# A change to a kernel

A Trainium2 kernel in raw Bass. Each change is traced through the code before it is run; then its result is given, and at the end why.

## The inputs

From the reference program:

~~~python
D_MODEL = 1024
BATCH = 1
SEQ = 512
DEPTH = 1
MIX_WIDTH = D_MODEL
POOL_WIDTH = D_MODEL // 4
POOL_WINDOWS = (2, 4, 8, 16)
POOL_GROUP = POOL_WIDTH // len(POOL_WINDOWS)
HEAD_DIM = 64
ATTN_WIDTH = MIX_WIDTH - POOL_WIDTH
N_HEADS = ATTN_WIDTH // HEAD_DIM
DILATED_CONFIGS = ((128, 1), (512, 4), (2048, 16))
BLOCK = 128
ROPE_THETA = 10000.0
IN_WIDTH = POOL_WIDTH + 3 * ATTN_WIDTH
_FF_RAW = -(-8 * D_MODEL // 3)
D_FF = ((_FF_RAW + 255) // 256) * 256
EPS = 1e-6
DEPTH_2 = 2
CHUNK = 64
N_MIXERS = 2
RET_HEADS = 4
RET_QK_DIM = 256
RET_V_DIM = 512
RET_IN = 2 * RET_HEADS * RET_QK_DIM + 2 * RET_HEADS * RET_V_DIM
SB_HEADS = 16
SB_HEAD_DIM = D_MODEL // SB_HEADS
SB_QBLOCK = 128
FFN_HIDDEN = -(-(8 * D_MODEL) // (3 * 256)) * 256
N_RET = (DEPTH_2 + 1) // 2
N_SB = DEPTH_2 // 2
_drawn_inputs = setup_inputs
def setup_inputs(seed=0):
    out = dict(first_inputs(seed))
    for name, value in second_inputs(seed + 1).items():
        if name != "x":
            out[name + "_2"] = value
    return out
def setup_inputs(seed=0):
    import zlib
    import numpy as np
    out = dict(_drawn_inputs(seed))
    spreads = {}
    factors = {'mix_norm_2': 3.348,
     'ffn_norm_2': 4.622,
     'ret_out_norm_2': 7.667,
     'sb_q_norm_2': 99.496,
     'sb_k_norm_2': 99.315}
    for name, (base, spread) in spreads.items():
        noise = np.random.default_rng([zlib.crc32(name.encode()), seed]).standard_normal(out[name].shape)
        drawn = base * np.exp(spread * noise) if base else spread * noise
        out[name] = __import__('jax').numpy.asarray(drawn.astype(out[name].dtype))
    for name, factor in factors.items():
        out[name] = (out[name] * factor).astype(out[name].dtype)
    return out
~~~

## The kernel

This version passes the check below. Parts that the changes do not touch are left out, as marked.

~~~python
from contextlib import ExitStack
import numpy as np
import concourse.bass as bass
from concourse import mybir
P = 128
T = 512
D = 1024
DC = D // P
FF = 2816
FC = FF // P
HALF = FC // 2
POOL_TILES = 2
# ... lines 13 to 27 left out
U_RET = U_DOWN1 + 2 * DC
RET_UNITS = 2 * RET_QT + 2 * RET_VT
U_RETO = U_RET + RET_H * RET_UNITS
# ... lines 31 to 37 left out
STRETCHES = [(U_DOWN1, DC, False), (2 * DC, HALF, True), (U_DOWN2 - U_RET, DC, False), (2 * DC, HALF, True),
# ... lines 39 to 53 left out
class Unit:
    def __init__(self, first, i=0, step=0):
        assert step % 2 == 0
        self.s = first % 2
        self.m = i * (step // 2) + first // 2 if step else first // 2
        self.first = first
    def __add__(self, n):
        u = Unit(self.first + n)
        u.m = self.m + ((self.first + n) // 2 - self.first // 2)
        return u
    @property
    def index(self):
        return self.m * 2 + self.s
class Steps:
    def __init__(self, eng, sem):
        self.eng, self.sem, self.base, self.n, self.start = eng, sem, 0, 0, 0
    def at(self, index, per, but=0):
# ... lines 71 to 75 left out
    def done(self, ins):
        ins.then_inc(self.sem, 1)
        self.n += 1
    def wait(self, back=0):
        self.eng.wait_ge(self.sem, self.base + self.n - back)
def build(nc, ins, out_t):
    ctx = ExitStack()
    with ctx:
# ... lines 84 to 87 left out
        def sem(name):
            return ctx.enter_context(nc.semaphore(name))
# ... lines 90 to 99 left out
        ACC = sb("ACC", [P, T])
        SQ = scratch([(f"SQ{s}", [P, T]) for s in range(2)])
# ... lines 102 to 106 left out
        MEAN = sb("MEAN", [P, P])
# ... lines 108 to 123 left out
        BACK = {U_FFN1 + 1: 4, U_FFN1 + 2: 4, U_RET + 1: 4}
# ... lines 125 to 130 left out
        def back(u):
            return BACK.get(u.index, 2) if isinstance(u.m, int) else 2
# ... lines 133 to 158 left out
        MASK, V3, SQ3 = ACC, SQ[0], SQ[1]
        TRI32, HEADMEAN32 = ZS[:, 0, 0:2 * P], ZS[:, 0, 2 * P:3 * P]
        CONSTS = [(IDENT[:], "ident"), (MEAN[:], "mean"), (BIAS[:], "bias"), (CS1[:], "cos1"), (SN1[:], "sin1"),
                  (INV[:], "inv_counts"), (WPOOL[:], "w_pool")]
        N_CONST = len(CONSTS)
        SUMS = {1: 1, 3: 2, 5: 3, 6: 4, 7: 5}
        MEANS = {0: 1, 2: 2, 4: 3, 5: 4, 6: 5, 7: 6}
        POOL_DONE = (2, 5)
        PAIR_DONE = (1, 3, 4, 6, 7, 8)
        POOL_SUMS = {1: (0, 1), 2: (1, 1), 3: (1, 4)}
        POOL_ENDS = {1: 0, 3: 1}
        B = [ctx.enter_context(nc.psum_tensor(f"B{n}", [P, T], F32)) for n in range(8)]
        s_raw = [sem(f"raw_landed{s}") for s in range(2)]
        s_hi = sem("weights_hi")
        s_lo = sem("weights_lo")
        s_hi_used = sem("weights_hi_used")
        s_unit = sem("unit_done")
        s_warm = sem("warm_up_zeroed")
        s_x_in = [sem(f"x_landed{c}") for c in range(DC)]
        s_first = sem("first_half_weights_landed")
        s_second = sem("rest_of_first_weights_landed")
        s_third = sem("rest_of_second_weights_landed")
        s_first_hi = sem("first_half_weights_hi")
        s_first_lo = sem("first_half_weights_lo")
        s_gains = sem("gains_landed")
        s_const = sem("constants_landed")
        s_squared = sem("squared")
        s_sq_used = sem("square_added")
        s_zeroed = sem("sum_zeroed")
        s_sum_hi = sem("sum_hi")
        s_sum_lo = sem("sum_lo")
        s_mean_r = sem("mean_matrix_rounded")
        s_mean = sem("mean_ready")
        s_root = sem("root_ready")
        s_rb = sem("rnorm_ready")
        s_h_hi = sem("input_hi")
        s_h = sem("input_ready")
# ... lines 196 to 202 stand in the diff
        f_x = sem("first_half_updated")
        f_h_hi = sem("first_half_input_hi")
        f_h = sem("first_half_input_ready")
        s_f = sem("tile_scaled")
        s_x_new = sem("x_updated")
        s_out = sem("output_stored")
        s_gate = sem("gate_scaled")
        s_silu = sem("silu_done")
        s_up = sem("up_scaled")
        s_hidden = sem("hidden_done")
        s_m_hi = sem("mixed_hi")
        s_m = sem("mixed_ready")
        s_dve = sem("vector_steps")
        s_act = sem("scalar_steps")
        def gain(base, c):
            return GAINS[:, bass.ds(c + base, 1)]
        def wait_unit(eng, u):
            eng.wait_ge(s_unit, u.index + 1)
        def split_hi(act, u, chunks):
            if not chunks:
                return
            raw, wh, _ = place(u, chunks)
            act.wait_ge(s_raw[u.s], u.m * 16 + 16)
            if isinstance(u.m, int) and u.index in OWN:
                act.wait_ge(s_unit, OWN_FREE[u.index])
            elif not (isinstance(u.m, int) and u.index < 2):
                act.wait_ge(s_hi_used, u.index + 1 - back(u))
            if isinstance(u.m, int) and u.index == 4:
                act.wait_ge(s_lo, 3)
            act.copy(wh, raw).then_inc(s_hi, 1)
        def use_unit(pe, u, bank, chunks, xh, xl, k0=0, start=True, stop=True, before=None):
            if before is not None:
                start_unit(pe, u, bank, chunks, xh, xl, before, k0, start)
                finish_unit(pe, u, bank, chunks, xh, xl, before, k0, stop)
                return
            high_part(pe, u, bank, chunks, xh, xl, k0, start)
            low_part(pe, u, bank, chunks, xh, k0, stop)
        def high_part(pe, u, bank, chunks, xh, xl, k0=0, start=True, halfway=None, at=DC // 2):
# ... lines 241 to 248 left out
        def low_part(pe, u, bank, chunks, xh, k0=0, stop=True):
# ... lines 250 to 254 left out
            mm.then_inc(s_unit, 1)
        def start_unit(pe, u, bank, chunks, xh, xl, before, k0=0, start=True):
# ... lines 257 to 267 left out
        def some_chunks(pe, u, bank, which, xh, xl, before, weights=None):
# ... lines 269 to 277 left out
        def finish_unit(pe, u, bank, chunks, xh, xl, before, k0=0, stop=True, weights=None):
# ... lines 279 to 282 left out
            pe.matmul(bank, wl[:, c, :], xh[:, k0 + c, :], start=False, stop=stop).then_inc(s_unit, 1)
        BY_HALVES = 4
        FIRST, SECOND = slice(0, T // 2), slice(T // 2, T)
# ... lines 286 to 368 left out
        def _(sp):
            def load_unit(u, source, chunks):
                if isinstance(u.m, int) and (u.index in OWN or u.index in BACK):
                    sp.wait_ge(s_raw[u.s], u.m * 16)
                if not (isinstance(u.m, int) and (u.index < 2 or u.index in OWN)):
                    sp.wait_ge(s_lo, u.index + 1 - back(u))
# ... lines 375 to 377 left out
            for count, chunks, large in STRETCHES:
# ... lines 379 to 414 left out
                if first == U_RET:
# ... lines 416 to 425 left out
                    load_unit(Unit(U_LAST + 1), stream[at[large] + U_LAST + 1 - U_SB], chunks)
                    start = (U_LAST - U_SB) // 2 + 1
                if start < count // 2:
                    with sp.Fori(start, count // 2) as i:
                        for n in range(2):
                            load_unit(Unit(first + n, i, 2), stream[i * 2 + (at[large] + n)], chunks)
                first += count
                at[large] += count
            for c in range(DC):
                sp.wait_ge(s_taken, 8 * 5 + c + 1)
                sp.dma_start(out_t[:, c, :], X[:, c, :]).then_inc(s_out, 16)
            sp.wait_ge(s_out, 16 * DC)
        @block.gpsimd
        def _(pool):
            def split_lo(u, chunks):
                raw, wh, wl = place(u, chunks)
                pool.wait_ge(s_hi, u.index + 1)
                if not (isinstance(u.m, int) and (u.index < 2 or u.index in OWN)):
                    pool.wait_ge(s_unit, u.index + 1 - back(u))
                pool.tensor_tensor(wl, raw, wh.bitcast(F32), ALU.subtract).then_inc(s_lo, 1)
            pool.memset(RB[:], 0.0).then_inc(s_warm, 1)
            pool.memset(UP[:], 0.0).then_inc(a_zero, 1)
            pool.memset(WA[:], 0.0).then_inc(a_zero, 1)
            pool.memset(WB[:], 0.0).then_inc(a_zero, 1)
            first = 0
            cuts = [(U_OUT1 + 6, DC), (U_FFN1 + 4 - U_OUT1 - 6, DC), (U_DOWN1 - U_FFN1 - 4, DC), (14, HALF), (2, HALF), (6, DC)]
            stretches = cuts + [(STRETCHES[2][0] - 6, DC), (U_SB - U_DOWN2, HALF), (2, DC), (U_LAST - U_SB - 2, DC),
                                (U_DOWN3 - U_LAST, DC), (U_END - U_DOWN3, HALF)]
            for count, chunks in stretches:
                start = 0
                if first == 0:
                    pool.wait_ge(s_h, DC)
                    split_lo(Unit(1), chunks)
                    pool.wait_ge(s_sq_used, DC)
                    for n in range(2, 6):
                        split_lo(Unit(n), chunks)
# ... lines 462 to 468 stand in the diff
                            pool.wait_ge(s_lo, Unit(U_RET + 4).index)
                        split_lo(Unit(first + n), chunks)
                    start = count // 2
                if first == U_SB + 2:
                    pool.wait_ge(b_sql, 1)
                    split_lo(Unit(U_SB + 2), chunks)
                    pool.wait_ge(b_qk, 2)
                    split_lo(Unit(U_SB + 3), chunks)
                    start = 1
                if first == U_LAST:
                    pool.wait_ge(s_hi, Unit(U_LAST).index + 1)
                    pool.wait_ge(b_z, 8 * PAIRS3)
                    pool.wait_ge(b_lo, 2 * PAIRS3)
                    pool.tensor_tensor(WL4[:], RAW4[:], WH4[:].bitcast(F32), ALU.subtract).then_inc(s_lo, 1)
                    split_lo(Unit(U_LAST + 1), chunks)
                    start = 1
                if start < count // 2:
                    with pool.Fori(start, count // 2) as i:
                        for n in range(2):
                            split_lo(Unit(first + n, i, 2), chunks)
                first += count
        @block.tensor
        def _(pe):
            def mean_of_sum(n):
                if n == 0:
                    pe.wait_ge(s_sq_used, DC)
                    pe.matmul(B[7][:], MEAN[:], ACC[:], start=True, stop=True).then_inc(s_mean, 1)
                    return
                pe.wait_ge(s_mean_r, 1)
                pe.wait_ge(s_sum_lo, MEANS[n] - 1)
                pe.matmul(B[7][:], MEANR[:], ACCH[:], start=True, stop=False)
                pe.matmul(B[7][:], MEANR[:], ACCL[:], start=False, stop=True).then_inc(s_mean, 1)
            def ready_h(which):
# ... lines 502 to 508 stand in the diff
                    pe.wait_ge(s_lo, u.index + 1)
                    for c in range(chunks):
                        for out, half in outs:
                            pe.matmul(out, wh[:, c, :], xh[:, c, half], start=(c == 0), stop=False)
                            mm = pe.matmul(out, wh[:, c, :], xl[:, c, half], start=False, stop=False)
                        if c == chunks - 1:
                            mm.then_inc(s_hi_used, 1)
                        for out, half in outs:
                            mm = pe.matmul(out, wl[:, c, :], xh[:, c, half], start=False, stop=False)
                    mm.then_inc(s_unit, 1)
                k0, u = chunks * (len(units) - 1), units[-1]
                _, wh, wl = place(u, chunks)
                pe.wait_ge(s_hi, u.index + 1)
                pe.wait_ge(s_lo, u.index + 1)
                out, half = outs[0]
                for c in range(chunks):
                    pe.matmul(out, wh[:, c, :], xh[:, k0 + c, half], start=(k0 + c == 0), stop=False)
# ... lines 526 to 538 stand in the diff
                for c in range(chunks):
# ... lines 540 to 547 stand in the diff
                pe.wait_ge(s_lo, Unit(u0 + 2).index + 1)
                def chunk(c, half, ready_hi, ready, first=False):
                    ready_hi()
                    for bank, wh, wl in units:
                        pe.matmul(bank[:, half], wh[:, c, :], HH[:, c, half], start=first, stop=False)
                        pe.matmul(bank[:, half], wl[:, c, :], HH[:, c, half], start=False, stop=False)
                    if first:
                        second_mean(n, mean)
                    ready()
                    for bank, wh, wl in units:
                        pe.matmul(bank[:, half], wh[:, c, :], HL[:, c, half], start=False, stop=False)
                for c in range(BY_HALVES):
                    chunk(c, FIRST, lambda: pe.wait_ge(f_h_hi, c + 1), lambda: pe.wait_ge(f_h, c + 1), first=(c == 0))
                for c in range(DC - 2):
                    chunk(c, SECOND if c < BY_HALVES else slice(0, T), lambda: pe.wait_ge(s_h_hi, 8 * which + c + 1),
                          lambda: pe.wait_ge(s_h, 8 * which + c + 1))
                pe.wait_ge(s_h, 8 * which + DC - 1)
                for bank, wh, _ in units:
                    pe.matmul(bank[:], wh[:, DC - 2, :], HH[:, DC - 2, :], start=False, stop=False)
                    pe.matmul(bank[:], wh[:, DC - 2, :], HL[:, DC - 2, :], start=False, stop=False)
                pe.wait_ge(s_h, 8 * which + DC)
                for bank, wh, _ in units:
                    pe.matmul(bank[:], wh[:, DC - 1, :], HH[:, DC - 1, :], start=False, stop=False)
                    pe.matmul(bank[:], wh[:, DC - 1, :], HL[:, DC - 1, :], start=False, stop=False).then_inc(s_hi_used, 1)
                for bank, _, wl in units:
                    pe.matmul(bank[:], wl[:, DC - 2, :], HH[:, DC - 2, :], start=False, stop=False)
                    pe.matmul(bank[:], wl[:, DC - 1, :], HH[:, DC - 1, :], start=False, stop=True).then_inc(s_unit, 1)
            def ffn(f, u0, before, n=None):
                def pair(i, before=None):
                    if before is None:
                        pe.wait_ge(s_gate, i + FC * f)
                    use_unit(pe, Unit(u0, i, 2), B[0][:], DC, HH, HL, before=before)
                    if before is not None and n is not None:
                        mean_of_sum(n)
                    if before is None:
                        pe.wait_ge(s_up, i + FC * f)
                    use_unit(pe, Unit(u0 + 1, i, 2), B[1][:], DC, HH, HL)
# ... lines 585 to 598 left out
            def outputs(o, u0, per, chunks, xh, xl, before, started=0, halves=None):
                def two(i, before=None, back=1):
                    for b in range(2):
                        if before is None:
                            pe.wait_ge(s_taken, i * 2 + (8 * o + b - back))
# ... lines 604 to 609 left out
                if started > 2:
                    use_unit(pe, Unit(u0 + 3), B[6][:], chunks, xh, xl)
                    two(2, back=3)
# ... lines 613 to 742 left out
            def first_unit(u, bank):
# ... lines 744 to 756 left out
                mm.then_inc(s_unit, 1)
# ... lines 758 to 771 left out
            def head_mean(h):
                if isinstance(h, int):
                    pe.wait_ge(r_acc, h * 3 + 3)
                    pe.matmul(B[7][:], MEAN[:], ACC[:], start=True, stop=True).then_inc(r_mean, 1)
# ... lines 776 to 779 left out
            def ret_head(h, first):
                def unit(n):
                    return Unit(U_RET + n, h, RET_UNITS)
                def project(n, bank):
                    use_unit(pe, unit(n), B[bank][:], DC, HH, HL)
                def project_v(n):
                    u = unit(n)
                    pe.wait_ge(s_hi, u.index + 1)
                    if first:
# ... lines 789 to 805 left out
                        mm.then_inc(s_unit, 1)
# ... lines 807 to 818 left out
                    mm.then_inc(s_unit, 1)
                def first_v():
                    def chunk(c, blocks, ready_hi, ready, done=False):
# ... lines 822 to 836 left out
                        if done:
                            mm.then_inc(s_hi_used, 1)
                        mm = pe.matmul(B[tb][:], HH[:, c, a], wl, start=False, stop=False)
                        if done:
                            mm.then_inc(s_unit, 1)
# ... lines 842 to 844 left out
                    for c in range(4):
                        chunk(c, (2, 3) if c < BY_HALVES else range(TB), lambda: pe.wait_ge(s_h_hi, 8 * 2 + c + 1),
                              lambda: pe.wait_ge(s_h, 8 * 2 + c + 1), done=(c % 2 == 1))
# ... lines 848 to 934 left out
            def stick_stage(j, jp, a, ap):
# ... lines 936 to 950 left out
                def later(h):
# ... lines 952 to 954 left out
                    def add(weights, bank, o, at, w, start=False, stop=False, parts=(SPH, SPL)):
# ... lines 956 to 963 left out
                    add(LATER[:], b0, 0, T_AT[0], 512, start=True)
                    if j is not None:
                        pe.wait_ge(b_xlo, hd * 2 + 1)
                        add(ALL[:], b0, P, 0, 384, stop=True, parts=(XH, XL)).then_inc(b_later, 1)
                    else:
                        add(ALL[:], b0, P, T_AT[1], 384)
                        add(ALL[:], b0, 256, T_AT[2], 256)
                        add(ALL[:], b0, 384, T_AT[3], P, stop=True).then_inc(b_later, 1)
                    if j is None and h == 1:
                        pe.wait_ge(b_arg, hd * 3 - 1)
                    add(LATER[:], b1, 0, T_AT[1], 512, start=True)
                    if j is not None:
                        pe.wait_ge(b_xlo, hd * 2 + 2)
                        add(ALL[:], b1, P, 384, 256, stop=True, parts=(XH, XL)).then_inc(b_later, 1)
                    else:
                        add(ALL[:], b1, P, T_AT[2], 256)
                        add(ALL[:], b1, 256, T_AT[3], P, stop=True).then_inc(b_later, 1)
                    if h == 1:
                        pe.wait_ge(b_arg, hd * 3)
                    add(LATER[:], b2, o2, T_AT[2], 256, start=True)
                    add(ALL[:], b2, o2 + P, T_AT[3], P, stop=True).then_inc(b_later, 1)
# ... lines 985 to 1070 left out
        def _(act):
            EPSC = GAINS[:, G_EPS:G_EPS + 1]
            def square(n, c, b, src):
                if not (n == 0 and isinstance(c, int) and c < 2):
                    act.wait_ge(s_sq_used, c + (8 * n - 1))
                act.activation(SQ[b][:], src, ACT.Square).then_inc(s_squared, 1)
            def input_hi(c, g):
                act.activation(HH[:, c, :], X[:, c, :], ACT.Copy, scale=gain(g, c)).then_inc(s_h_hi, 1)
            def sum_hi(n):
                act.wait_ge(s_sq_used, 8 * n + 8)
                act.copy(ACCH[:], ACC[:]).then_inc(s_sum_hi, 1)
            def root(n):
                act.wait_ge(s_mean, MEANS[n])
                act.activation(ACC[:], B[7][:], ACT.Ln, bias=EPSC).then_inc(s_root, 1)
                act.wait_ge(s_root, n + 1)
                act.activation(RB[:], ACC[:], ACT.Exp, scale=-0.5).then_inc(s_rb, 1)
# ... lines 1087 to 1120 left out
                            input_hi(c, gain_next)
                act.preload_act_table_set(LOG_EXP)
                if begun:
                    two(0, chunks, begun=True)
                if begun and per == 1:
                    two(1, chunks, ahead=True)
                with act.Fori((2 if per == 1 else 1) if begun else 0, DC // 2 - 1) as i:
                    two(i, chunks)
                two(DC // 2 - 1, chunks_after)
            def outputs_post(o, n, u0, per, chunks, gain_post, ahead, behind):
                def take_square(c, b, u):
                    act.wait_ge(s_unit, u.index + 1)
                    square(n, c, b, B[b][:])
                def take(c, b):
                    act.activation(F[:, c, :], B[b][:], ACT.Copy, scale=gain(gain_post, c)).then_inc(s_taken, 1)
                def two(i):
                    for b in range(2):
                        for q in range(per):
                            split_hi(act, Unit(u0 + per * b + q + 2, i, 2 * per), chunks)
                        take_square(i * 2 + b, b, Unit(u0 + per * b + per - 1, i, 2 * per))
                        take(i * 2 + b, b)
                act.preload_act_table_set(LOG_EXP)
                with act.Fori(0, DC // 2 - 2) as i:
                    two(i)
                two(DC // 2 - 2)
                for u in ahead:
                    split_hi(act, Unit(u), HALF if u < u0 + DC * per and per == 2 else DC)
                take_square(DC - 2, 0, Unit(u0 + 7 * per - 1))
                for u in behind:
                    split_hi(act, Unit(u), DC)
                take(DC - 2, 0)
            def after_post(t, n, last, updated, banks, means, gain_post, g, split=None):
                b0, b1 = (B[b][:, 0:T // 2] for b in banks)
                m0, m1 = (B[b][:, 0:T // 2] for b in means)
                def hi_first(c):
                    act.wait_ge(f_x, t * BY_HALVES + c + 1)
                    act.activation(HH[:, c, FIRST], X[:, c, FIRST], ACT.Copy, scale=gain(g, c)).then_inc(f_h_hi, 1)
# ... lines 1158 to 1164 stand in the diff
                hi_first(0)
                act.wait_ge(s_unit, last + 1)
# ... lines 1167 to 1173 stand in the diff
                hi_first(3)
                act.activation(F[:, DC - 1, FIRST], b0, ACT.Copy, scale=gain(gain_post, DC - 1))
                act.activation(F[:, DC - 1, SECOND], b1, ACT.Copy, scale=gain(gain_post, DC - 1)).then_inc(s_taken, 1)
                for c in range(DC):
                    half = SECOND if c < BY_HALVES else slice(0, T)
                    act.wait_ge(s_x_new, updated + c + 1)
                    act.activation(HH[:, c, half], X[:, c, half], ACT.Copy, scale=gain(g, c)).then_inc(s_h_hi, 1)
                    if split is not None and c in (4, 6):
                        split_hi(act, split + (c - 4) // 2, DC)
                    act.activation(SQ4[:, c, :], X[:, c, :], ACT.Square).then_inc(s_squared, 1)
            small = ins["w_small"].rearrange("u p (c n) -> u p c n", c=DC)
            def load_x(c):
                act.dma_start(X[0:64, c, :], ins["x_t"][0:64, c, :]).then_inc(s_x_in[c], 16)
            load_x(0)
            act.preload_act_table_set(LOG_EXP)
            load_x(1)
            act.dma_start(RAW[0][0:64, 0:4, :], small[0][0:64, 0:4, :]).then_inc(s_first, 16)
            load_x(2)
            load_x(3)
            act.dma_start(RAW[0][0:64, 4:DC, :], small[0][0:64, 4:DC, :]).then_inc(s_second, 16)
            act.wait_ge(s_gains, 16)
            for c in range(DC):
                act.wait_ge(s_x_in[c], 32)
                input_hi(c, G_MIX1)
                if c < 2:
                    load_x(2 * c + 4)
                    load_x(2 * c + 5)
                if c == 2:
                    act.dma_start(RAW[1][:, 4:DC, :], small[1][:, 4:DC, :]).then_inc(s_third, 16)
                if c == 1:
                    act.wait_ge(s_first, 32)
                    act.copy(WH[0][:, 0:4, :], RAW[0][:, 0:4, :]).then_inc(s_first_hi, 1)
                if c == 3:
                    act.wait_ge(s_raw[0], 16)
                    act.wait_ge(s_second, 16)
                    act.copy(WH[0][:, 4:DC, :], RAW[0][:, 4:DC, :]).then_inc(s_hi, 1)
            act.wait_ge(s_third, 16)
            split_hi(act, Unit(1), DC)
            for c in range(DC):
                act.activation(SQ4[:, c, :], X[:, c, :], ACT.Square).then_inc(s_squared, 1)
# ... lines 1214 to 1216 left out
            act.copy(MEANR[:], MEAN[:]).then_inc(s_mean_r, 1)
            root(0)
# ... lines 1219 to 1288 left out
            root(2)
            ffn(0, U_FFN1, HALF, ahead=((None, None), (None, Unit(U_FFN1 + 6)), (None, Unit(U_FFN1 + 7))))
            outputs_post(1, 3, U_DOWN1, 2, HALF, G_POSTF1, (U_DOWN1 + 14, U_DOWN1 + 15), (U_RET, U_RET + 1))
            after_post(1, 3, U_DOWN1 + 15, DC, (6, 5), (7, 4), G_POSTF1, G_MIX2, Unit(U_RET + 2))
            act.dma_start(CS2[:], ins["cos2"]).then_inc(r_tab, 16)
            act.dma_start(SN2[:], ins["sin2"]).then_inc(r_tab, 16)
            split_hi(act, Unit(U_RET + 4), DC)
            split_hi(act, Unit(U_RET + 5), DC)
            sum_hi(4)
            root(4)
            def ret_tail(h, splits, after_first=None):
                if not isinstance(h, int):
                    act.wait_ge(r_acc, h * 3 + 3)
                    act.copy(ACCH[:], ACC[:]).then_inc(r_sum_hi, 1)
                act.preload_act_table_set(LOG_EXP)
                act.wait_ge(r_mean, h + 1)
                act.activation(ACC[:], B[7][:], ACT.Ln, bias=EPSC, scale=D / (RET_VT * P)).then_inc(r_root, 1)
                act.wait_ge(r_root, h + 1)
                act.activation(ACC[:], ACC[:], ACT.Exp, scale=-0.5).then_inc(r_ro, 1)
# ... lines 1308 to 1314 left out
            def ret_head(h):
                first = isinstance(h, int) and h == 0
                def unit(n):
                    return Unit(U_RET + n, h, RET_UNITS)
                def copy_v(tb):
                    act.activation(VT2[:, tb, :], B[tb][:], ACT.Copy, scale=RBT[:, tb:tb + 1]).then_inc(r_v, 1)
                def take_values(d, bank):
# ... lines 1322 to 1327 left out
                    act.activation(SQ[d % 2][:], B[bank][:], ACT.Square).then_inc(r_sq, 1)
# ... lines 1329 to 1342 left out
                act.wait_ge(s_unit, unit(3).index + 1)
# ... lines 1344 to 1361 left out
            root(5)
# ... lines 1363 to 1367 left out
            root(6)
# ... lines 1369 to 1496 left out
            root(7)
# ... lines 1498 to 1500 left out
        def _(dve):
            steps = Steps(dve, s_dve)
            def zero_sum(n):
                dve.memset(ACC[:], 0.0).then_inc(s_zeroed, 1)
            def add_square(n, c, b):
                dve.wait_ge(s_squared, c + (8 * n + 1))
                dve.wait_ge(s_zeroed, SUMS[n])
                if not (n == 0 and isinstance(c, int) and c == 0):
                    dve.wait_ge(s_sq_used, c + 8 * n)
                dve.tensor_tensor(ACC[:], ACC[:], SQ[b][:], ALU.add).then_inc(s_sq_used, 1)
# ... lines 1511 to 1533 left out
            def outputs(o, n, u0, per, post, which=None, g=None, by_halves=False, third=None):
                def two(i, banks=(0, 1)):
                    for b in range(2):
                        c = i * 2 + b
                        if not post:
                            wait_unit(dve, Unit(u0 + (2 + b if by_halves else per * b + per - 1), i, 2 * per))
                            dve.tensor_tensor(X[:, c, :], X[:, c, :], B[banks[b]][:], ALU.add).then_inc(s_taken, 1)
                        if n is not None:
                            add_square(n, c, b)
                        if g is not None:
                            dve.wait_ge(s_taken, c + (8 * o + 1))
                            input_lo(which, c, g)
                if n is not None:
                    zero_sum(n)
                def update(c, bank):
                    wait_unit(dve, Unit(u0 + c))
                    dve.tensor_tensor(X[:, c, :], X[:, c, :], B[bank][:], ALU.add).then_inc(s_taken, 1)
                def rest(c):
                    add_square(n, c, c % 2)
                    input_lo(which, c, g)
                if third is not None:
                    for c, bank in enumerate((0, 1, third[0])):
                        update(c, bank)
                    rest(0)
                    rest(1)
                    update(3, third[1])
                    rest(2)
                    rest(3)
                with dve.Fori(0 if third is None else 2, DC // 2 - (1 if post else 0)) as i:
                    two(i)
                if post:
                    add_square(n, DC - 2, 0)
            def sum_lo(n):
                dve.wait_ge(s_sum_hi, MEANS[n] - 1)
                dve.tensor_tensor(ACCL[:], ACC[:], ACCH[:].bitcast(F32), ALU.subtract).then_inc(s_sum_lo, 1)
            def add_squares(n):
                for c in range(1, DC):
                    dve.wait_ge(s_squared, 8 * n + c + 1)
                    if c == 1:
                        dve.tensor_tensor(ACC[:], SQ4[:, 0, :], SQ4[:, 1, :], ALU.add).then_inc(s_sq_used, 2)
                    else:
                        dve.wait_ge(s_sq_used, 8 * n + c)
                        dve.tensor_tensor(ACC[:], ACC[:], SQ4[:, c, :], ALU.add).then_inc(s_sq_used, 1)
# ... lines 1577 to 1583 stand in the diff
                def scale(c, half, done):
                    dve.tensor_tensor(F[:, c, half], F[:, c, half], RB[:, half], ALU.mult).then_inc(done, 1)
                def update(c, half, done):
                    dve.tensor_tensor(X[:, c, half], X[:, c, half], F[:, c, half], ALU.add).then_inc(done, 1)
                def lo(c, half, done):
                    dve.scalar_tensor_tensor(out=HL[:, c, half], in0=X[:, c, half], scalar=gain(g, c),
                                             in1=HH[:, c, half].bitcast(F32), op0=ALU.mult,
                                             op1=ALU.subtract).then_inc(done, 1)
                def scale_first(c):
                    scale(c, FIRST, f_f)
                def update_first(c):
                    dve.wait_ge(f_f, t * BY_HALVES + c + 1)
                    update(c, FIRST, f_x)
                def lo_first(c):
                    dve.wait_ge(f_x, t * BY_HALVES + c + 1)
                    dve.wait_ge(f_h_hi, t * BY_HALVES + c + 1)
                    lo(c, FIRST, f_h)
                def rest(c):
                    return SECOND if c < BY_HALVES else slice(0, T)
                def scale_rest(c):
                    if c == DC - 1:
                        dve.wait_ge(s_taken, base + DC)
                    scale(c, rest(c), s_f)
                def update_rest(c):
                    dve.wait_ge(s_f, base + c + 1)
                    update(c, rest(c), s_x_new)
                def lo_rest(c):
# ... lines 1611 to 1616 stand in the diff
                update_first(0)
# ... lines 1618 to 1623 stand in the diff
                update_first(3)
                lo_first(2)
                rnorm(root)
                scale_rest(0)
                scale_rest(1)
                update_rest(0)
                lo_first(3)
                for c in range(DC):
                    if c + 2 < DC:
                        scale_rest(c + 2)
                    if c + 1 < DC:
                        update_rest(c + 1)
                    lo_rest(c)
                    if c in lows:
                        weights_lo(Unit(lows[c]))
                add_squares(n)
                sum_lo(n)
            dve.wait_ge(s_gains, 16)
            for c in range(DC):
                dve.wait_ge(s_x_in[c], 32)
                input_lo(0, c, G_MIX1)
                if c == 1:
                    dve.wait_ge(s_first, 32)
                    dve.wait_ge(s_first_hi, 1)
                    dve.tensor_tensor(WL[0][:, 0:4, :], RAW[0][:, 0:4, :], WH[0][:, 0:4, :].bitcast(F32),
                                      ALU.subtract).then_inc(s_first_lo, 1)
                if c == 3:
                    dve.wait_ge(s_raw[0], 16)
                    dve.wait_ge(s_second, 16)
                    dve.wait_ge(s_hi, 1)
                    dve.tensor_tensor(WL[0][:, 4:DC, :], RAW[0][:, 4:DC, :], WH[0][:, 4:DC, :].bitcast(F32),
                                      ALU.subtract).then_inc(s_lo, 1)
            add_squares(0)
            rnorm(0)
            dve.wait_ge(a_zero, 3)
            dve.wait_ge(s_const, 16 * N_CONST)
            for tab in (CS1, SN1):
                steps.done(dve.tensor_tensor(tab[:], tab[:], RB[:], ALU.mult))
# ... lines 1662 to 1669 left out
            def doubled(dst, src, by, rows=slice(0, P)):
                pstep(dve.tensor_tensor(dst[rows, pad:], src[rows, pad:], src[rows, pad - by:pad + T - by], ALU.add))
            def take_pools():
                for t in range(POOL_TILES):
                    dve.wait_ge(s_unit, t + 1)
# ... lines 1675 to 1685 left out
            def attn_stage(j, a):
# ... lines 1687 to 1695 left out
                def rotate(n):
# ... lines 1697 to 1701 left out
                    dve.tensor_tensor((QT1, KT1)[n][:, jp, :], RT[:, 0, :], RT[:, 1, :], ALU.add).then_inc(a_qk, 1)
# ... lines 1703 to 1715 left out
                def mask(h):
                    hd = a * 2 + h
                    full, rest = ((2, 3), (5, 6))[h]
                    for n, (tb, bank, at) in enumerate(((3, full, 0), (2, rest, 0), (0, rest, 384), (1, 4, 256 * h))):
# ... lines 1720 to 1723 left out
                        dve.tensor_tensor_reduce(PR[:, h, S_AT[tb]:S_AT[tb] + w], B[bank][:, at:at + w],
                                                 BIAS[:, T - w:T], 1.0, -3.0e38, ALU.add, ALU.max,
# ... lines 1726 to 1750 left out
                if a is not None:
                    normalise(1)
                if j is not None:
                    rotate(0)
                    if a is not None and a - 1 in POOL_ENDS:
                        pool_lo(POOL_ENDS[a - 1])
                if j is None:
                    copy_probs(0)
                if a is not None and not first_a:
                    mixed_lo(a - 1)
                if j is not None:
                    if a in POOL_SUMS:
                        pool_sums(*POOL_SUMS[a])
                    times_cos(1)
                if a is not None and j is not None:
                    copy_probs(0)
                if j is not None:
                    if first:
                        take_pools()
                    if a in POOL_ENDS:
                        pool_averages(POOL_ENDS[a])
                    rotate(1)
                    if a in POOL_ENDS:
                        pool_differences(POOL_ENDS[a])
                if a is not None:
                    copy_probs(1)
                if j is not None:
                    scale_v()
                else:
                    mixed_lo(a)
            attn_stage(0, None)
            for j in range(1, PAIRS1):
                attn_stage(j, j - 1)
            attn_stage(None, PAIRS1 - 1)
            outputs(0, 1, U_OUT1, 1, True)
            after_post(0, 0, 1, G_FFN1, 2, 1)
# ... lines 1787 to 1792 stand in the diff
            dve.tensor_tensor(CS2[:], CS2[:], RB[:], ALU.mult).then_inc(r_cs, 1)
            dve.tensor_tensor(SN2[:], SN2[:], RB[:], ALU.mult).then_inc(r_cs, 1)
            dve.wait_ge(r_cs, 2)
            RET_STEPS = 2 * 3 + RET_VT
            def ret_tail(h):
                if not isinstance(h, int):
                    dve.wait_ge(r_sum_hi, h + 1)
                    dve.tensor_tensor(ACCL[:], ACC[:], ACCH[:].bitcast(F32), ALU.subtract).then_inc(r_sum_lo, 1)
                dve.wait_ge(r_ro, h + 1)
                for d in range(RET_VT):
                    dve.wait_ge(r_oc, h * RET_VT + d + 1)
                    steps.done(dve.scalar_tensor_tensor(out=O2[:, d, :], in0=O2[:, d, :],
                                                        scalar=gain(G_RET, h * RET_VT + d), in1=ACC[:],
                                                        op0=ALU.mult, op1=ALU.mult))
                    dve.wait_ge(r_sg, h * RET_VT + d + 1)
                    steps.wait()
                    dve.tensor_tensor(O2[:, d, :], O2[:, d, :], SG2[:, d, :], ALU.mult).then_inc(r_p, 1)
                    if d:
                        lo(h, d - 1)
                lo(h, RET_VT - 1)
            def ret_head(h):
                first = isinstance(h, int) and h == 0
                steps.at(h, RET_STEPS, 0 if first else RET_VT)
                def unit(n):
                    return Unit(U_RET + n, h, RET_UNITS)
                def rotate(n, dst):
                    x1, x2 = (B[b][:] for b in ((4, 5), (6, 0))[n])
                    wait_unit(dve, unit(4 + 2 * n))
                    steps.done(dve.tensor_tensor(TA[:], x1, CS2[:], ALU.mult))
                    steps.done(dve.tensor_tensor(dst[:, 1, :], x1, SN2[:], ALU.mult))
                    wait_unit(dve, unit(5 + 2 * n))
                    steps.done(dve.tensor_tensor(TC[:], x2, SN2[:], ALU.mult))
                    steps.wait()
                    dve.tensor_tensor(dst[:, 0, :], TA[:], TC[:], ALU.subtract).then_inc(r_qk, 1)
                    dve.wait_ge(r_qk, h * 4 + 2 * n + 1)
                    dve.tensor_tensor(TA[:], x2, CS2[:], ALU.mult).then_inc(r_taken, 2)
                    dve.wait_ge(r_taken, h * TAKEN + (2 * n + 2))
                    dve.tensor_tensor(dst[:, 1, :], dst[:, 1, :], TA[:], ALU.add).then_inc(r_qk, 1)
                    dve.wait_ge(r_qk, h * 4 + 2 * n + 2)
                def scale(n, bank, dst, done):
                    wait_unit(dve, unit(n))
                    dve.tensor_tensor(dst[:], B[bank][:], RB[:], ALU.mult).then_inc(done, 1)
                def add_squares(d):
                    dve.wait_ge(r_sq, h * RET_VT + d + 1)
                    if d == 1:
                        dve.tensor_tensor(ACC[:], SQ[0][:], SQ[1][:], ALU.add).then_inc(r_acc, 1)
                    else:
                        dve.wait_ge(r_acc, h * 3 + d - 1)
                        dve.tensor_tensor(ACC[:], ACC[:], SQ[d % 2][:], ALU.add).then_inc(r_acc, 1)
# ... lines 1842 to 1879 left out
            def stick_stage(j, jp, a, ap):
# ... lines 1881 to 1883 left out
                def take_z(h):
                    full, rest = ((2, 3), (5, 6))[h]
                    for n, (sb_, bank, at) in enumerate(((0, full, 0), (1, rest, 0), (3, rest, 384), (2, 4, 256 * h))):
# ... lines 1887 to 1889 left out
                        dve.scalar_tensor_tensor(out=ZS[:, h, T_AT[sb_]:T_AT[sb_] + w], in0=B[bank][:, at:at + w],
                                                 scalar=0.125, in1=MASK[:, 0:w], op0=ALU.mult,
                                                 op1=ALU.add).then_inc(b_zs, 1)
# ... lines 1893 to 1898 left out
                def softplus(h):
                    hd = a * 2 + h
                    dve.wait_ge(b_lg, hd + 1)
                    dve.scalar_tensor_tensor(out=SP[:, h, :], in0=ZS[:, h, :], scalar=0.0, in1=LG[:, h, :],
                                             op0=ALU.max, op1=ALU.add).then_inc(b_sp, 1)
# ... lines 1904 to 1908 left out
                def add_blocks(h):
                    hd = a * 2 + h
                    dve.wait_ge(b_lo, hd + 1)
                    dve.tensor_tensor(SP[:, h, 1152:1280], SP[:, h, 1152:1280], SP[:, h, 896:1024],
                                      ALU.add).then_inc(b_sum, 1)
                    dve.wait_ge(b_sum, hd * 2 + 1)
                    dve.tensor_tensor(SP[:, h, 640:896], SP[:, h, 640:896], SP[:, h, 1024:1280],
                                      ALU.add).then_inc(b_sum, 1)
# ... lines 1917 to 2018 left out
def tables():
    p, t = np.arange(P)[:, None], np.arange(T)[None, :]
    out = {"ident": np.eye(P), "mean": np.full((P, P), 1.0 / D)}
    def angles(half, index):
        freqs = np.power(np.float32(10000.0), (-(np.arange(half) / half)).astype(np.float32)).astype(np.float32)
# ... lines 2024 to 2092 left out
def kernel(**inputs):
# ... lines 2094 to 2098 left out
    ins = {k.removeprefix("in_"): nc.dram_tensor(k, a.shape, mybir.dt.from_np(a.dtype), kind="ExternalInput").ap()
# ... lines 2100 to 2105 left out
~~~

## The check

Each version is built for the chip and then run in the instruction-level simulator with its race detector on. The run must end, and the outputs must be finite and agree with the reference within bounds. A version can fail by a data race, a semaphore race, a deadlock, NaN or inf, wrong values, a read of memory that it has not written, or a refusal by the build. The simulator fills memory that was never written with NaN and refuses most reads of bytes that still belong to an earlier tile.

## Change 1, to the kernel above

~~~diff
--- before.py
+++ after.py
@@ -196,7 +196,8 @@
         s_taken = sem("tile_taken")
         f_out = sem("first_half_out")
         f_squared = sem("first_half_squared")
-        f_mean = sem("first_half_mean")
+        f_mean = sem("mean_of_half")
+        f_added = sem("first_half_square_added")
         f_root = sem("first_half_root")
         f_rb = sem("first_half_rnorm")
         f_f = sem("first_half_scaled")
@@ -462,7 +463,7 @@
                     start = 3
                 if first in (U_OUT1 + 6, U_DOWN1 + 14, U_RET):
                     for n in range(count):
-                        if first + n in (U_RET + 2, U_RET + 3):
+                        if first + n < U_RET + 4 and first == U_RET:
                             continue
                         if first + n == U_RET + 4:
                             pool.wait_ge(s_sq_used, 8 * 4 + 8)
@@ -502,7 +503,7 @@
                 return lambda k: pe.wait_ge(s_h, 8 * which + k + 1)
             def last_by_halves(n, t, units, chunks, xh, xl, banks, means):
                 outs = [(B[b][:, 0:T // 2], half) for b, half in zip(banks, (FIRST, SECOND))]
-                mean_first, mean_second = (B[b][:, 0:T // 2] for b in means)
+                mean_first = B[means[0]][:, 0:T // 2]
                 for u in units[:-1]:
                     _, wh, wl = place(u, chunks)
                     pe.wait_ge(s_hi, u.index + 1)
@@ -526,13 +527,16 @@
                     pe.matmul(out, wh[:, c, :], xl[:, k0 + c, half], start=False, stop=False)
                     mm = pe.matmul(out, wl[:, c, :], xh[:, k0 + c, half], start=False, stop=(c == chunks - 1))
                 mm.then_inc(f_out, 1)
-                pe.wait_ge(s_sq_used, 8 * n + 7)
-                pe.matmul(mean_first, MEAN[:], ACC[:, FIRST], start=True, stop=False)
-                pe.matmul(mean_second, MEAN[:], ACC[:, SECOND], start=True, stop=False)
-                pe.wait_ge(f_squared, t + 1)
-                pe.matmul(mean_first, MEAN[:], SQ[1][:, FIRST], start=False, stop=True).then_inc(f_mean, 1)
+                if not t:
+                    pe.wait_ge(s_sq_used, 8 * n + 7)
+                    pe.matmul(mean_first, MEAN[:], ACC[:, FIRST], start=True, stop=False)
+                    pe.wait_ge(f_squared, t + 1)
+                    pe.matmul(mean_first, MEAN[:], SQ[1][:, FIRST], start=False, stop=True).then_inc(f_mean, 1)
                 out, half = outs[1]
                 for c in range(chunks):
+                    if t and c == 5:
+                        pe.wait_ge(f_added, 1)
+                        pe.matmul(mean_first, MEAN[:], ACC[:, FIRST], start=True, stop=True).then_inc(f_mean, 1)
                     pe.matmul(out, wh[:, c, :], xh[:, k0 + c, half], start=(k0 + c == 0), stop=False)
                     mm = pe.matmul(out, wh[:, c, :], xl[:, k0 + c, half], start=False, stop=False)
                 mm.then_inc(s_hi_used, 1)
@@ -540,8 +544,8 @@
                     mm = pe.matmul(out, wl[:, c, :], xh[:, k0 + c, half], start=False, stop=(c == chunks - 1))
                 mm.then_inc(s_unit, 1)
             def second_mean(n, bank):
-                pe.wait_ge(s_squared, 8 * n + 8)
-                pe.matmul(B[bank][:, 0:T // 2], MEAN[:], SQ[1][:, SECOND], start=False, stop=True).then_inc(s_sq_used, 1)
+                pe.wait_ge(s_sq_used, 8 * n + 8)
+                pe.matmul(B[bank][:, 0:T // 2], MEAN[:], ACC[:, SECOND], start=True, stop=True).then_inc(f_mean, 1)
             def first_units_after_post(u0, which, n, mean):
                 units = [(B[bank], *place(Unit(u0 + k))[1:]) for k, bank in enumerate((2, 3, 4))]
                 pe.wait_ge(s_hi, Unit(u0 + 2).index + 1)
@@ -1158,7 +1162,7 @@
                 act.wait_ge(f_out, t + 1)
                 act.wait_ge(s_sq_used, 8 * n + 6)
                 act.activation(SQ[1][:, FIRST], b0, ACT.Square).then_inc(f_squared, 1)
-                act.wait_ge(f_mean, t + 1)
+                act.wait_ge(f_mean, 2 * t + 1)
                 act.activation(ACC[:, FIRST], m0, ACT.Ln, bias=EPSC).then_inc(f_root, 1)
                 act.wait_ge(f_root, t + 1)
                 act.activation(RB[:, FIRST], ACC[:, FIRST], ACT.Exp, scale=-0.5).then_inc(f_rb, 1)
@@ -1167,7 +1171,7 @@
                 act.activation(SQ[1][:, SECOND], b1, ACT.Square).then_inc(s_squared, 1)
                 hi_first(1)
                 hi_first(2)
-                act.wait_ge(s_sq_used, 8 * n + 8)
+                act.wait_ge(f_mean, 2 * t + 2)
                 act.activation(ACC[:, SECOND], m1, ACT.Ln, bias=EPSC).then_inc(s_root, 1)
                 act.wait_ge(s_root, n + 1)
                 act.activation(RB[:, SECOND], ACC[:, SECOND], ACT.Exp, scale=-0.5).then_inc(s_rb, 1)
@@ -1577,7 +1581,7 @@
             def weights_lo(u):
                 raw, wh, wl = place(u)
                 dve.wait_ge(s_hi, u.index + 1)
-                dve.wait_ge(s_unit, u.index - 1)
+                dve.wait_ge(s_unit, u.index + 1 - back(u))
                 dve.wait_ge(s_lo, u.index)
                 dve.tensor_tensor(wl, raw, wh.bitcast(F32), ALU.subtract).then_inc(s_lo, 1)
             def after_post(t, base, which, g, n, root, lows={}):
@@ -1611,6 +1615,12 @@
                     dve.wait_ge(s_x_new, base + c + 1)
                     dve.wait_ge(s_h_hi, 8 * which + c + 1)
                     lo(c, rest(c), s_h)
+                def add_last(half, done):
+                    dve.tensor_tensor(ACC[:, half], ACC[:, half], SQ[1][:, half], ALU.add).then_inc(done, 1)
+                if t:
+                    dve.wait_ge(f_squared, t + 1)
+                    dve.wait_ge(s_sq_used, 8 * root + 7)
+                    add_last(FIRST, f_added)
                 dve.wait_ge(f_rb, t + 1)
                 scale_first(0)
                 scale_first(1)
@@ -1618,6 +1628,9 @@
                 scale_first(2)
                 update_first(1)
                 lo_first(0)
+                dve.wait_ge(s_squared, 8 * root + 8)
+                dve.wait_ge(s_sq_used, 8 * root + 7)
+                add_last(SECOND, s_sq_used)
                 update_first(2)
                 scale_first(3)
                 lo_first(1)
@@ -1787,6 +1800,8 @@
             rnorm(2)
             ffn(0, U_FFN1, ((2, 3), (4, 5), (0, 1), (2, 3)))
             outputs(1, 3, U_DOWN1, 2, True)
+            weights_lo(Unit(U_RET))
+            weights_lo(Unit(U_RET + 1))
             after_post(1, DC, 2, G_MIX2, 4, 3, lows={4: U_RET + 2, 7: U_RET + 3})
             rnorm(4)
             dve.wait_ge(r_tab, 32)
~~~

### Trace

1. Hunks in diff order.
 - Semaphores: `f_mean` gets a new hardware name, and `f_added` is new.
 - Pool: the skip now covers every unit below `U_RET + 4` in the stretch starting at `U_RET`, that is `U_RET` to `U_RET+3`.
 - `last_by_halves`: `mean_second` goes. With t=0 the first-half mean stays two matmuls. With t=1 it is one matmul on ACC at c == 5, behind `f_added`.
 - `second_mean`: waits `s_sq_used` 8n+8, runs one matmul on `ACC[:, SECOND]` with start=True, increments `f_mean`.
 - ScalarE: waits on `f_mean` 2t+1 and 2t+2.
 - `weights_lo`: the `s_unit` threshold becomes `u.index + 1 - back(u)`.
 - VectorE `after_post`: `add_last` on FIRST (t=1) and on SECOND (both t).
 - VectorE main line: `weights_lo` of `U_RET` and `U_RET+1` before `after_post(1, ...)`.

2. `f_mean` counts. At t=0 `mean_first` with SQ[1] gives 1 and `second_mean` gives 2; at t=1 the single mean gives 3 and `second_mean` gives 4. ScalarE waits 1, 2, 3, 4. All increments come from TensorE, whose matmuls complete in program order as the Trainium skill (TensorE page) states, so each threshold names one matmul.

3. `s_sq_used` counts. Post `outputs` for n=1 and n=3 runs the loop for c = 0..5 and then `add_square(n, DC - 2, 0)`, reaching 8n+7. The eighth increment was TensorE's and is now `add_last(SECOND, s_sq_used)`, after `dve.wait_ge(s_sq_used, 8 * root + 7)`. The calls pass root = 1 and root = 3, matching n. The total 8n+8 is kept, so `add_squares(2)` still finds 16 and `add_squares(4)` finds 32. Increments are ordered, each behind a wait on the previous value.

4. Does t=1 lose ordering on ACC FIRST? VectorE waits `f_squared` 2 and `s_sq_used` 31, so the sum of seven squares has landed and SQ[1] FIRST has been written. It adds and raises `f_added` to 1; TensorE waits for that 1 before reading ACC FIRST. ScalarE overwrites ACC FIRST with Ln only after `f_mean` 3. The read-after-write on one VectorE queue needs a semaphore, as the Trainium skill (VectorE page) warns; the wait on 31 supplies it.

5. ACC SECOND. VectorE waits `s_squared` 8·root+8, which ScalarE increments with `SQ[1][:, SECOND]`, and `s_sq_used` 8·root+7. TensorE reads ACC SECOND after 8n+8, and ScalarE writes it after `f_mean` 2t+2. At t=0 ScalarE may be writing ACC FIRST meanwhile, but the columns are 0..255 against 256..511. The SQ[1] reads finish before `f_mean` 2t+2, so the later SQ4 squares on ScalarE are ordered even if SQ4 shares those bytes.

6. What relied on 8n+8 meaning that TensorE had finished reading? The printed reader is ScalarE's second Ln, now moved to `f_mean`. `rnorm(root)` and the later `add_squares(n)` on VectorE follow `s_rb`, hence that Ln; the body of `rnorm` is left out, but its role is unchanged. Pool's wait is for 8·4+8, the next sum, and is not affected.

7. PSUM at t=1: banks (6, 5), means (7, 4). The inserted matmul writes bank 7 with start=True while bank 5 holds an open group; per the Trainium skill (PSUM page) a first matmul clears bits over its own bank only, so bank 5 keeps its sum. `second_mean` has start=True and stop=True and needs no earlier write to its bank. At t=0 its call stands after units in banks 2, 3, 4 have written columns 0..255; the mean bank is on a left-out line, but the old version kept a partial sum in those same columns across these writes, so it is a different bank. ScalarE reads after `f_mean`, so there is no collision between this write and that read.

8. `c == 5` must occur. U_DOWN1 units have HALF = 22 // 2 = 11 chunks, c = 0..10, so the mean runs once. `mm` is reassigned after it in the same trip, so the `s_hi_used` increment still lands on the last high-part matmul.

9. Can TensorE at c = 5 hang? `f_added` needs `f_squared` 2, from ScalarE after `f_out` 2, which TensorE has already issued. VectorE must first pass both new `weights_lo` calls. `U_RET`: `s_hi` U_RET+1, `s_unit` U_RET+1-2 = U_RET-1, `s_lo` U_RET. The unit count U_RET-1 means U_DOWN1+14 is complete, which is `units[:-1]` in `last_by_halves`, issued before `f_out`. `s_lo` U_RET comes from Pool's split of U_DOWN1+15, whose inputs are ScalarE's `ahead` splits.

10. `s_hi` for U_RET and U_RET+1: ScalarE's `behind` tuple splits both before `take(DC - 2, 0)` and before `after_post`, so it does not need `f_added`. U_RET needs `s_hi_used` U_RET-1, raised by unit U_DOWN1+14. U_RET+1 has back 4, so U_RET-2. The loads need `s_lo` U_RET-1 and U_RET-2, both from Pool. No cycle appears.

11. `weights_lo(U_RET+1)`: `s_unit` U_RET+2-4 = U_RET-2, the threshold Pool used for that unit; the old `u.index - 1` = U_RET would have waited for unit U_RET-1, which is itself behind `f_added`. The changed threshold avoids that cycle. For U_RET+2 and U_RET+3, back is 2 and the value is unchanged. The `place` buffers are left out, but Pool called it with the same units under the same waits.

12. Handover of `s_lo`. Pool ends at U_RET; VectorE raises U_RET+1, U_RET+2, then U_RET+3 and U_RET+4 through `lows={4: U_RET + 2, 7: U_RET + 3}`, each behind `s_lo` u.index. Pool at n=4 waits `s_lo` U_RET+4. The stretch has count 6, so n = 4 and 5 remain Pool's. Every unit is split once, in order.

13. `second_mean` now depends on VectorE passing `lo_first(0)`, which needs `f_h_hi` 4t+1 from `hi_first(0)`. That needs `f_x`, `f_f` and `f_rb`, then `f_mean` 2t+1, all before. `s_squared` needs `s_unit` last+1, which TensorE has issued. At t=0 TensorE stands in chunk 0 waiting for 8n+8 while VectorE needs nothing more from it. At t=1 the caller's lines in `first_v` are left out; the same chain applies.

14. Operands: VectorE adds fp32 SBUF tiles at equal start partitions, and the MEAN by ACC matmul has fp32 operands in a form `mean_of_sum(0)` already uses. Nothing grows in SBUF.

15. Weighing: the riskiest access is the t=1 chain, TensorE stalled at c = 5 on an add that VectorE issues only after two weight splits. It is closed by `dve.wait_ge(s_unit, u.index + 1 - back(u))` together with the `behind` splits. No fault is found in the printed lines; the residue is in unseen `place` and `first_v`. The forecast is a pass.

Verdict before the run: it passes the check (chance of passing: 86 in 100).

### Result

The version passed the check. It also gave the right result on a Trainium2 chip.

## Why change 1 passed

A near version deadlocked:

~~~text
DeadlockException: Deadlock detected!
simulate(): machine quiescent with 52 timeline(s) still parked — deadlock:
  core 0 I-2587: parked on SemWait { wait: SyncWait { sync_type: semaphore, id: 137, ant_name: Some("first_half_square_added"), wait_mode: sem_ge_imm, wait_value: Some(1), wait_reg: None }, receive_overhead_ns: 29 }
  core 0 I-2603: p
~~~

From that version to this one:

~~~diff
--- before.py
+++ after.py
@@ -1582,5 +1582,5 @@
                 raw, wh, wl = place(u)
                 dve.wait_ge(s_hi, u.index + 1)
-                dve.wait_ge(s_unit, u.index - 1)
+                dve.wait_ge(s_unit, u.index + 1 - back(u))
                 dve.wait_ge(s_lo, u.index)
                 dve.tensor_tensor(wl, raw, wh.bitcast(F32), ALU.subtract).then_inc(s_lo, 1)
~~~

It holds because TensorE stops inside unit `U_DOWN1 + 15`, and nothing that VectorE needs before raising `f_added` depends on that unit finishing. At `if t and c == 5:` TensorE waits `f_added` 1. VectorE raises it in `add_last(FIRST, f_added)`, but its queue first runs `weights_lo(Unit(U_RET))` and `weights_lo(Unit(U_RET + 1))`. Unit `U_RET - 1` is `U_DOWN1 + 15`.

With `dve.wait_ge(s_unit, u.index + 1 - back(u))` the thresholds are U_RET - 1 and, since `BACK` gives `U_RET + 1` a 4, U_RET - 2. Both are met by `U_DOWN1 + 14` and earlier units.

The near version had `u.index - 1`, so `U_RET + 1` waited for U_RET, the completion of `U_DOWN1 + 15`. That unit's `s_unit` increment is behind `pe.wait_ge(f_added, 1)`. The message shows a wait on `first_half_square_added` for 1 parked for ever; the rest of the message is cut, but the one line that differs is the `s_unit` wait in `weights_lo`, so VectorE was held there.

Before the change Pool split these units with the same `back(u)`, and TensorE's wait on VectorE inside that unit, `pe.wait_ge(s_sq_used, 8 * n + 7)`, was for a count that VectorE reaches in `outputs`, with no weight split of `U_RET` or `U_RET + 1` before it. The deciding rule comes from the code: a queue executes its waits in order, so none before an increment may need what that increment releases.

The trace in hindsight. Step 11 decided it: it computed the new threshold U_RET - 2 for `U_RET + 1` and the old one U_RET, and named the cycle that the near version met. Steps 9 and 10 closed the other waits before `f_added`.

One remark in step 5 is false, without harm: VectorE passes `dve.wait_ge(f_rb, t + 1)` before `add_last(SECOND, s_sq_used)`, so ScalarE has already finished its Ln into `ACC[:, FIRST]` and is not writing it meanwhile.

Steps 2, 9, 11 and 13 lean on left-out lines: the callers in `first_v` and of `last_by_halves`, and `place`. The pass settles their ordering doubts for the simulator; the chip result adds a right result there.

To carry over. When work is moved onto an engine's queue ahead of an increment that another engine awaits in mid-unit, compute each moved wait's threshold, including per-unit exceptions such as `BACK`, and check that it does not count the unit being held.
